# A change to a kernel

A Trainium2 kernel in Tile. Each change is traced through the code before it is run; then its result is given, and at the end why.

## The inputs

From the reference program:

~~~python
D_MODEL = 1024
BATCH = 1
SEQ = 2048
DEPTH = 1
N_HEADS = 16
N_KV_HEADS = 4
HEAD_DIM = 64
ATTN_WIDTH = N_HEADS * HEAD_DIM
KV_WIDTH = N_KV_HEADS * HEAD_DIM
WINDOW = 128
BLOCK = 128
REL_BUCKETS = 32
REL_MAX_DIST = 128
NEG_INF = -1e30
HYENA_WIDTH = 1024
HYENA_ORDER = 2
SHORT_CONV = 3
FILTER_EMB = 33
FILTER_HIDDEN = 64
DECAY_FAST = 0.3
DECAY_SLOW = 1.5
DECAY_TARGET = 1e-2
N_BRANCHES = 2
SPLIT_SIZES = (ATTN_WIDTH, KV_WIDTH, KV_WIDTH, ATTN_WIDTH,
               (HYENA_ORDER + 1) * HYENA_WIDTH, HYENA_WIDTH, N_BRANCHES * D_MODEL)
IN_COLS = ATTN_WIDTH + 2 * KV_WIDTH + ATTN_WIDTH + (HYENA_ORDER + 1) * HYENA_WIDTH + HYENA_WIDTH + N_BRANCHES * D_MODEL
DEEPNORM_ALPHA = (2 * DEPTH) ** 0.25
DEEPNORM_BETA = (8 * DEPTH) ** -0.25
LN_EPS = 1e-5
kernel_name = "hybrid_swa_hyena_deepnorm_encoder"
_drawn_inputs = setup_inputs
def setup_inputs(seed: int = 0) -> dict:
    key = jax.random.key(seed)
    ks = jax.random.split(key, 24)
    f32 = jnp.float32
    nrm = lambda k, shape, sc: jax.random.normal(k, shape, f32) * sc
    L_ = DEPTH
    C3 = (HYENA_ORDER + 1) * HYENA_WIDTH
    return {
        "x": nrm(ks[0], (BATCH, SEQ, D_MODEL), 1.0),
        "w_in": nrm(ks[1], (L_, D_MODEL, IN_COLS), D_MODEL ** -0.5),
        "rel_bias": nrm(ks[2], (REL_BUCKETS, N_HEADS), 0.5),
        "attn_sink": nrm(ks[3], (L_, N_HEADS), 0.5),
        "conv_w": nrm(ks[4], (L_, SHORT_CONV, C3), SHORT_CONV ** -0.5),
        "conv_b": nrm(ks[5], (L_, C3), 0.01),
        "filt_w1": nrm(ks[6], (L_, FILTER_EMB, FILTER_HIDDEN), FILTER_EMB ** -0.5),
        "filt_b1": nrm(ks[7], (L_, FILTER_HIDDEN), 0.1),
        "filt_w2": nrm(ks[8], (L_, FILTER_HIDDEN, FILTER_HIDDEN), FILTER_HIDDEN ** -0.5),
        "filt_b2": nrm(ks[9], (L_, FILTER_HIDDEN), 0.1),
        "filt_w3": nrm(ks[10], (L_, FILTER_HIDDEN, FILTER_HIDDEN), FILTER_HIDDEN ** -0.5),
        "filt_b3": nrm(ks[11], (L_, FILTER_HIDDEN), 0.1),
        "filt_w4": nrm(ks[12], (L_, FILTER_HIDDEN, 2 * HYENA_WIDTH), 0.05 * FILTER_HIDDEN ** -0.5),
        "filt_freq": 1.0 + nrm(ks[13], (L_, FILTER_HIDDEN), 0.05),
        "hyena_skip": nrm(ks[14], (L_, HYENA_WIDTH), 1.0),
        "w_branch_attn": nrm(ks[15], (L_, ATTN_WIDTH, D_MODEL), DEEPNORM_BETA * ATTN_WIDTH ** -0.5),
        "w_branch_hyena": nrm(ks[16], (L_, HYENA_WIDTH, D_MODEL), DEEPNORM_BETA * HYENA_WIDTH ** -0.5),
        "w_out": nrm(ks[17], (L_, D_MODEL, D_MODEL), DEEPNORM_BETA * D_MODEL ** -0.5),
        "ln_g": 1.0 + nrm(ks[18], (L_, D_MODEL), 0.01),
        "ln_b": nrm(ks[19], (L_, D_MODEL), 0.01),
    }
def setup_inputs(seed=0):
    import zlib
    import numpy as np
    out = dict(_drawn_inputs(seed))
    spreads = {}
    factors = {'rel_bias': 8.0,
     'attn_sink': 8.0,
     'conv_b': 31.504,
     'filt_b1': 8.0,
     'filt_b2': 7.515,
     'filt_b3': 7.564,
     'filt_freq': 8.0,
     'w_branch_attn': 4.906,
     'ln_g': 33.704,
     'ln_b': 32.981}
    for name, (base, spread) in spreads.items():
        noise = np.random.default_rng([zlib.crc32(name.encode()), seed]).standard_normal(out[name].shape)
        drawn = base * np.exp(spread * noise) if base else spread * noise
        out[name] = __import__('jax').numpy.asarray(drawn.astype(out[name].dtype))
    for name, factor in factors.items():
        out[name] = (out[name] * factor).astype(out[name].dtype)
    return out
~~~

## The kernel

This version passes the check below. Parts that the changes do not touch are left out, as marked.

~~~python
import math
from contextlib import ExitStack
import concourse.bass as bass
import concourse.tile as tile
from concourse import mybir
from concourse._compat import with_exitstack
F32 = mybir.dt.float32
F32R = mybir.dt.float32r
AF = mybir.ActivationFunctionType
ALU = mybir.AluOpType
AX = mybir.AxisListType
P = 128
S = 2048
D = 1024
NH = 16
NKV = 4
HD = 64
KT = 8
NCH = 4
CH = 512
NBLK = 16
T_Q, T_K, T_V, T_AG, T_HY, T_HG, T_BR = 0, 8, 10, 12, 20, 44, 52
FILL_N, FILL_A, FILL_GAP, FILL_B, AY = 10, 0.52, 0.09, 0.31, 6
W_RING = 5
PRE = 2
LAST = (0.98, 0.99)
BR_AT = (range(6, 16, 2), range(0, 16, 2))
PARTS = ((0.5, 0.5, 1.0), (0.5, 0.5, 1.0))
BIGN = ("A11", "A12", "S2", "S1")
XOPS = ("A11", "A12", "S2", "S1", "S3", "A22", "S4")
XOP = dict(M1="A11", M2="A12", M3="S4", M4="A22", M5="S1", M6="S2", M7="S3")
WOP = dict(M1="B11", M2="B21", M3="B22", M4="T4", M5="T1", M6="T2", M7="T3")
TDEF = dict(T1=("B12", "B11"), T2=("B22", "T1"), T3=("B22", "B12"), T4=("B21", "T2"))
ACC = dict(M1=("Y", True), M2=("X", True), M3=("Z", False), M4=("Y", False), M5=("Z", True),
           M6=("Y", False), M7=("Y", False))
ALPHA = 2.0 ** 0.25
LN_EPS = 1e-5
MAGIC = 12582912.0
# ... lines 39 to 42 left out
def hybrid_layer_kernel(ctx: ExitStack, tc: tile.TileContext, a: dict, out: bass.AP):
    nc = tc.nc
    mm = nc.tensor.matmul
    def mmo(*args, **kw):
        tc.keep_in_program_order(nc.tensor.matmul(*args, **kw))
    def split(hi, lo, src, eng=None):
        nc.scalar.copy(out=hi, in_=src)
        return (eng or nc.vector).tensor_tensor(out=lo, in0=src, in1=hi.bitcast(F32), op=ALU.subtract)
    def raw_dma(o, i):
        nc.sync.dma_start(out=o.bitcast(F32), in_=i.bitcast(F32))
    dram = ctx.enter_context(tc.tile_pool(name="dram", bufs=1, space=bass.MemoryType.DRAM))
    const = ctx.enter_context(tc.tile_pool(name="const", bufs=1))
    ps = ctx.enter_context(tc.tile_pool(name="ps", bufs=1, space=bass.MemoryType.PSUM, reuse_waits="tile"))
# ... lines 56 to 58 left out
    def bank(k):
        if k in rota:
            turn[k] += 1
            k = rota[k][turn[k] % len(rota[k])]
        return ps.tile([P, CH], F32, name="ps_" + k, bufs=banks[k])
    zth_d = dram.tile([S, D], F32R, name="zth_d")
    ztl_d = dram.tile([S, D], F32R, name="ztl_d")
    xg_d = dram.tile([KT, P, S], F32R, name="xg_d")
    ag_d = dram.tile([KT, P, S], F32, name="ag_d")
    br_d = dram.tile([16, P, S], F32, name="br_d")
    ya_d = dram.tile([KT, P, S], F32R, name="ya_d")
    at_d = dram.tile([KT, P, S], F32, name="at_d")
    kk_d = dram.tile([NKV, P, S], F32R, name="kk_d")
    vv_d = dram.tile([NKV, P, NBLK, P], F32R, name="vv_d")
    zk_d = dram.tile([P, 32, 2, 2, CH], F32R, name="zk_d")
    gc_d = [dram.tile([P, 32, CH], F32R, name=f"gc_d{g}") for g in range(2)]
    s2_d = dram.tile([P, 32, 4, P], F32R, name="s2_d")
    ib_d = dram.tile([P, 2, 2, P], F32R, name="ib_d")
    yc_d = dram.tile([S, D], F32, name="yc_d")
    vec_d = dram.tile([NH, 512], F32, name="vec_d")
    rep_d = dram.tile([NH, P, 512], F32, name="rep_d")
    q_d = dram.tile([KT, P, S], F32R, name="q_d")
    xi_d = {n: dram.tile([P, 4, CH], F32R, name="xi_" + n) for n in XOPS}
    h_d = dram.tile([P, 64, 32], F32, name="h_d")
    ident = const.tile([P, P], F32, name="ident")
    sink = const.tile([P, NH], F32, name="sink")
    def transpose(o, i):
        return nc.tensor.transpose(out=o, in_=i, identity=ident)
    def transpose_o(o, i):
        tc.keep_in_program_order(transpose(o, i))
    def pool(name):
        return tc.tile_pool(name=name, bufs=1, reuse_waits="tile")
# ... lines 91 to 93 left out
    big = ctx.enter_context(tc.tile_pool(name="big", bufs=1, side="right", reuse_waits="tile"))
    def big_tiles(n):
        return tuple(big.tile([P, 4, CH], F32R, name=f"x{n}{p}") for p in "hl")
    def load_big(key, engs, stage):
        wh, wl, tiles = [], [], []
        for n in BIGN:
            tiles.append(big_tiles(n))
            for t, w in zip(tiles[-1], (wh, wl)):
                v = t.rearrange("p (a b) c -> p a (b c)", a=2)
                w += [v[:, 0], v[:, 1]]
        yield wh, wl
        for i, (h, l) in enumerate(tiles):
            for k in range(4):
                r = stage()
                nc.sync.dma_start(out=r, in_=a[key][:, 2 * i + k // 2, k % 2 * CH:k % 2 * CH + CH])
                split(h[:, k], l[:, k], r, engs[k % 2])
                yield
    with p1:
        xpool = fx.enter_context(tc.tile_pool(name="xpool", bufs=1, side="right", reuse_waits="tile"))
        wpool = px.enter_context(tc.tile_pool(name="wpool", bufs=1, side="right", reuse_waits="tile"))
        edge = const.tile([P, 24, 2], F32, name="edge")
        gedge = const.tile([P, KT], F32, name="gedge")
        zedge = const.tile([P, KT], F32, name="zedge")
        cw = const.tile([P, 24, 4], F32, name="cw")
        def consts():
            nc.sync.dma_start(out=cw, in_=a["conv"])
            nc.sync.dma_start(out=ident, in_=a["ident"])
            nc.sync.dma_start(out=sink, in_=a["attn_sink"].partition_broadcast(P))
        xops, xparts = {}, {}
        def x_half():
            return xpool.tile([P, 2, CH], F32R, name="xq", bufs=12)
        def alloc_x():
            for n in XOPS:
                parts = [big_tiles(n)] if n in BIGN else [(x_half(), x_half()) for _ in range(2)]
                xparts[n] = parts
                xops[n] = [[t[i][:, k] for t in parts for k in range(4 // len(parts))] for i in range(2)]
        def w_raw():
            return wpool.tile([P, KT, P], F32, name="w_raw", bufs=3)
        def w_tmp():
            return wpool.tile([P, 4, P], F32, name="w_tmp", bufs=3)
        def load_x(p, c, k, dst):
            nc.sync.dma_start(out=dst, in_=a["xT"][:, 2 * p + c, k::4])
        def sums_x(k, r0, r1, tmp, engs):
            def op(i0, i1, f=ALU.subtract):
                o = tmp()
                nc.vector.tensor_tensor(out=o, in0=i0, in1=i1, op=f)
                return o
            s1 = op(r1[:, 0], r1[:, 1], ALU.add)
            s2 = op(s1, r0[:, 0])
            split_x("S2", k, engs[0], s2)
            split_x("S1", k, engs[1], s1)
            s3 = op(r0[:, 0], r1[:, 0])
            split_x("S3", k, engs[2], s3)
            s4 = op(r0[:, 1], s2)
            split_x("A22", k, engs[3], r1[:, 1])
            split_x("S4", k, engs[4], s4)
        def split_x(n, k, e, src):
            h, l = xops[n]
            split(h[k], l[k], src, e)
        def sums_next(k):
            def tmp():
                return hyp[0].tile([P, CH], F32, name="xs", bufs=7)
            def op(o, i0, i1, f=ALU.subtract):
                nc.vector.tensor_tensor(out=o, in0=i0, in1=i1, op=f)
                return o
            def put(n, t):
                nc.sync.dma_start(out=xi_d[n][:, k].bitcast(F32), in_=t)
            r = {}
            for c, h in ((1, 0), (1, 1), (0, 0), (0, 1)):
                r[c, h] = tmp()
                nc.sync.dma_start(out=r[c, h], in_=a["xT"][:, 2 + c, k + 4 * h])
            s1 = op(tmp(), r[1, 0], r[1, 1], ALU.add)
            put("S1", s1)
            put("A22", r[1, 1])
            s2 = op(tmp(), s1, r[0, 0])
            put("S2", s2)
            put("A11", r[0, 0])
            put("S3", op(r[1, 0], r[0, 0], r[1, 0]))
            put("A12", r[0, 1])
            put("S4", op(s2, r[0, 1], s2))
        class Unit:
            def __init__(self, t0, t1, dst, done):
                self.t, self.dst, self.done = (t0, t1), dst, done
                self.raw, self.ops, self.tmp = None, {}, {}
            def load(self):
                if self.raw is None:
                    self.raw = [w_raw() for _ in range(2)]
                    for r, t in zip(self.raw, self.t):
                        nc.sync.dma_start(out=r, in_=a["w_in"][t])
            def src(self, n):
                if n[0] == "B":
                    return self.raw[int(n[2]) - 1][:, 4 * int(n[1]) - 4:4 * int(n[1])]
                if n not in self.tmp:
                    i0, i1 = (self.src(x) for x in TDEF[n])
                    self.tmp[n] = w_tmp()
                    w_sum[0].tensor_tensor(out=self.tmp[n], in0=i0, in1=i1, op=ALU.subtract)
                return self.tmp[n]
            def prep(self, m):
                self.load()
                v = self.src(WOP[m])
                h = wpool.tile([P, 4, P], F32R, name="w_h", bufs=W_RING)
                l = wpool.tile([P, 4, P], F32R, name="w_l", bufs=W_RING)
                last_split[:] = [split(h, l, v, nc.gpsimd)]
                self.ops[m] = h, l
        last_split = []
        w_sum = [nc.vector]
        nunit = [0]
        def stream(units, mmf, look=4, first=None):
            seq, prev = [], None
            for u in units + [None]:
                if prev:
                    seq += [(prev, m) for m in ("M2", "M6", "M5", "M7")]
                if u:
                    u.par = nunit[0] % 2
                    nunit[0] += 1
                    u.o = {}
                    seq.append((u, "M1"))
                if prev:
                    seq += [(prev, "M4"), (prev, "M3")]
# ... lines 213 to 240 left out
        def finish(u, m, o):
            def keep(n):
                u.tmp[n] = wpool.tile([P, CH], F32, name=n)
                nc.scalar.copy(out=u.tmp[n], in_=o)
            def add(ti, c, src, n):
                d = u.dst(ti, c)
                nc.vector.tensor_tensor(out=d, in0=src, in1=u.tmp.pop(n), op=ALU.add)
                u.done(ti, c, d)
            if m == "M1":
                keep("u1")
            elif m == "M2":
                add(0, 0, o, "u1")
            elif m == "M6":
                keep("u2")
            elif m == "M7":
                keep("u3")
                add(1, 1, u.o["Z"], "u3")
            elif m == "M4":
                d = u.dst(0, 1)
                nc.scalar.copy(out=d, in_=o)
                u.done(0, 1, d)
            elif m == "M3":
                add(1, 0, o, "u2")
        def run(gen):
            for _ in gen:
                pass
        def write_z(tp, q, j):
            zh = hyp[0].tile([P, 4, P], F32R, name="zh", bufs=2)
            zl = hyp[0].tile([P, 4, P], F32R, name="zl", bufs=2)
            split(zh, zl, tp.rearrange("p (i c) -> p i c", i=4))
            for t_, d_ in ((zh, zth_d), (zl, ztl_d)):
                raw_dma(d_[q * CH:(q + 1) * CH, j * P:(j + 1) * P].rearrange("(i p) c -> p i c", p=P), t_)
        hyp = [None]
        zh_v = zth_d.rearrange("(n m) c -> n m c", m=64)
        zl_v = ztl_d.rearrange("(n m) c -> n m c", m=64)
        def load_s1z(pl):
            s1z = pl.tile([P, 2, P], F32R, name="s1z")
            nc.gpsimd.dma_start(out=s1z, in_=a["c_s1z"])
            return s1z
        def z_pairs(fl, s1z, g, p0):
            gs = slice(g * CH, (g + 1) * CH)
            zt = fl.tile([P, 2, CH], F32R, name="zt", bufs=2)
            for b in range(2):
                for part, v in enumerate((zh_v, zl_v)):
                    r0 = b * 64 + part * 32
                    raw_dma(zt[r0:r0 + 32], v[:, 2 * p0 + b:2 * p0 + b + 3:2, gs])
            for i in range(2):
                o = bank("a")
                mm(o, s1z[:, 0], zt[:, i], start=True, stop=False)
                mm(o, s1z[:, 1], zt[:, i], start=False, stop=True)
                zo = fl.tile([P, CH], F32, name="zo", bufs=2)
# ... lines 292 to 295 left out
        def hy_stage(p):
            base = 1024 * p
            with pool(f"hy{p}") as hy:
                hyp[0] = hy
                def raw(i):
                    t = hy.tile([P, 1026], F32, name="u", bufs=2) if i < 2 else \
                        hy.tile([P, 1025], F32, name="cv", bufs=3)
                    return t[:, 0:1024].rearrange("p (a c) -> p a c", a=2)
                def new_u(t):
                    u = hy.tile([P, 1026], F32, name="u", bufs=2)
                    if p == 0:
                        nc.gpsimd.memset(u[:, 0:2], 0.0)
                    else:
                        nc.gpsimd.tensor_copy(out=u[:, 0:2], in_=edge[:, t])
                    return u
                def conv(t, u):
                    y = hy.tile([P, 1025], F32, name="cv", bufs=3)
                    if p == 0:
                        nc.gpsimd.tensor_copy(out=edge[:, t], in_=u[:, 1024:1026])
                        nc.gpsimd.memset(y[:, 0:1], 0.0)
                    i0 = 1 - p
                    nc.scalar.activation(out=y[:, i0:1025], in_=u[:, i0 + 1:1026], func=AF.Identity,
                                         scale=cw[:, t, 1:2], bias=cw[:, t, 3:4])
                    for n, hi in ((0, 1025), (2, 1024)):
                        nc.vector.scalar_tensor_tensor(out=y[:, i0:hi], in0=u[:, i0 + n:hi + n],
                                                       scalar=cw[:, t, n:n + 1], in1=y[:, i0:hi],
                                                       op0=ALU.mult, op1=ALU.add)
                    return y
                def z_unit(j):
                    ts, us, ys, cnt = (8 + j, 16 + j), {}, {}, [0, 0]
                    def dst(ti, c):
                        if ti not in us:
                            us[ti] = new_u(ts[ti])
                        return us[ti][:, 2 + c * CH:2 + c * CH + CH]
                    def done(ti, c, d):
# ... lines 331 to 338 left out
                        if p == 1:
                            nc.gpsimd.tensor_copy(out=zedge[:, j:j + 1], in_=z[:, 0:1])
                        for q in range(2):
                            tp = bank("b")
# ... lines 343 to 346 left out
                        if p == 1 and j % 4 == 3:
                            tp = bank("b")
                            transpose(tp[0:4, 0:P], zedge[:, j - 3:j + 1])
                            zh = hy.tile([P, 4, P], F32R, name="zh", bufs=2)[0:4, 0]
                            zl = hy.tile([P, 4, P], F32R, name="zl", bufs=2)[0:4, 0]
                            split(zh, zl, tp[0:4, 0:P])
                            for t_, d_ in ((zh, zth_d), (zl, ztl_d)):
                                raw_dma(d_[1023, (j - 3) * P:(j + 1) * P].rearrange("(i c) -> i c", c=P), t_)
                        if p == 0:
                            with tc.issue_after(last_split[0].ins):
                                j4 = slice(4 * j, 4 * j + 4)
                                nc.gpsimd.dma_start(out=s2_d[:, j4], in_=a["c_s2"][:, j4])
                                if j == 0:
                                    nc.gpsimd.dma_start(out=ib_d, in_=a["c_ib"])
                            if 1 <= j <= 4:
                                sums_next(j - 1)
                    return Unit(T_HY + ts[0], T_HY + ts[1], dst, done)
                def g_unit(j):
                    us, gs, x0, cnt = {}, {}, {}, [0, 0]
                    def dst(ti, c):
                        if ti == 0:
                            if 0 not in us:
                                us[0] = new_u(j)
                            return us[0][:, 2 + c * CH:2 + c * CH + CH]
                        gs[c] = hy.tile([P, CH], F32, name="gate", bufs=2)
                        return gs[c]
                    def done(ti, c, d):
# ... lines 374 to 381 left out
                        for c in range(2):
                            xs = x[:, 1 + c * CH:1 + c * CH + CH]
                            nc.vector.tensor_tensor(out=xs, in0=xs, in1=gs[c], op=ALU.mult)
                        if p == 0:
                            nc.gpsimd.tensor_copy(out=gedge[:, j:j + 1], in_=gs[1][:, CH - 1:CH])
                            nc.sync.dma_start(out=xg_d[j, :, 0:1023].bitcast(F32), in_=x[:, 1:1024])
                        else:
                            nc.gpsimd.tensor_tensor(out=x[:, 0:1], in0=x[:, 0:1], in1=gedge[:, j:j + 1],
                                                    op=ALU.mult)
                            nc.sync.dma_start(out=xg_d[j, :, 1023:2048].bitcast(F32), in_=x)
# ... lines 392 to 396 left out
                if p == 0:
                    alloc_x()
                    units[0].load()
                    next(g)
                    r0 = [raw(i) for i in range(4)]
                    for k in range(4):
                        load_x(0, 0, k, r0[k])
                    for i, n in enumerate(("A11", "A12")):
                        for k in range(4):
                            split_x(n, k, nc.vector, r0[k][:, i])
                    r1 = []
                    for k in range(4):
                        r1.append(raw(4) if k % 2 == 0 else
                                  w_raw().rearrange("p a c -> p (a c)").rearrange("p (a c) -> p a c", a=2))
                        load_x(0, 1, k, r1[k])
                    consts()
                    for k in range(4):
                        sums_x(k, r0[k], r1[k],
                               lambda: hy.tile([P, CH], F32, name="xs", bufs=7),
                               (nc.vector, nc.vector, nc.gpsimd, nc.gpsimd, nc.gpsimd))
                    run(g)
                else:
                    for _ in range(9 * 84):
                        next(g)
                    s1z = load_s1z(hy)
                    for i in range(16):
                        z_pairs(hy, s1z, 0, 2 * i)
                        for _ in range(36):
                            next(g, None)
                    run(g)
        def ev_dst(pl):
            def dst(ti, c):
                return pl.tile([P, CH], F32, name="ev", bufs=2)
            return dst
        def store_unit(pl, t, d_, i, p, func=None):
            def done(ti, c, d):
                if func is not None:
                    nc.scalar.activation(out=d, in_=d, func=func)
                cc = 2 * p + c
                nc.sync.dma_start(out=d_[i + ti, :, cc * CH:(cc + 1) * CH].bitcast(F32), in_=d)
            return Unit(t, t + 1, ev_dst(pl), done)
        def k_unit(pl, p):
            def done(t, c, d):
                cc = 2 * p + c
                for h in range(2):
                    hr = slice(h * 64, h * 64 + 64)
                    ks = pl.tile([P, CH], F32R, name="ks", bufs=2)
                    nc.scalar.mul(out=ks[0:64], in_=d[hr], mul=0.125)
                    nc.vector.scalar_tensor_tensor(out=ks[64:128], in0=d[hr], scalar=0.125,
                                                   in1=ks[0:64].bitcast(F32), op0=ALU.mult, op1=ALU.subtract)
                    raw_dma(kk_d[2 * t + h, :, cc * CH:(cc + 1) * CH], ks)
            return Unit(T_K, T_K + 1, ev_dst(pl), done)
        def v_unit(pl, p):
            def done(t, c, d):
                cc = 2 * p + c
                tp = bank("c")
                for i in range(4):
                    transpose(tp[:, i * P:(i + 1) * P], d[:, i * P:(i + 1) * P])
                vs = pl.tile([P, 2, 4, 2, HD], F32R, name="vs")
                tpv = tp.rearrange("p (i h d) -> p h i d", i=4, h=2)
                for h in range(2):
                    split(vs[:, h, :, 0], vs[:, h, :, 1], tpv[:, h])
                    raw_dma(vv_d[2 * t + h, :, 4 * cc:4 * cc + 4], vs[:, h].rearrange("p i a d -> p i (a d)"))
            return Unit(T_V, T_V + 1, ev_dst(pl), done)
        def ag_units(pl, p, ts=range(0, KT, 2)):
            return [store_unit(pl, T_AG + t, ag_d, t, p, AF.Silu) for t in ts]
        def q_units(pl, p, ts=range(0, KT, 2)):
            return [store_unit(pl, T_Q + t, q_d, t, p) for t in ts]
        def br_units(pl, p, ts=range(0, 16, 2)):
            return [store_unit(pl, T_BR + t, br_d, t, p) for t in ts]
        def filter_mlp(fl):
            Hv = h_d.rearrange("p a b -> p (a b)")
            fv = fl.tile([P, 4], F32, name="fv")
            nc.sync.dma_start(out=fv, in_=a["filt_vec"])
            w1 = fl.tile([66, P], F32, name="w1")
            w2 = fl.tile([P, P], F32, name="w2")
            w3 = fl.tile([P, P], F32, name="w3")
# ... lines 474 to 476 left out
            for c in range(NCH):
                ft = fl.tile([66, CH], F32, name="ft", bufs=2)
                nc.sync.dma_start(out=ft, in_=a["feat"][:, c * CH:(c + 1) * CH])
                cur = ft
                for l, w in enumerate((w1, w2, w3)):
                    o = bank("a")
                    mm(o, w, cur, start=True, stop=True)
                    y = fl.tile([P, CH], F32, name="sy", bufs=2)
                    k = fl.tile([P, CH], F32, name="sk", bufs=2)
                    nc.vector.tensor_scalar(out=y, in0=o, scalar1=fv[:, l:l + 1], scalar2=fv[:, 3:4],
                                            op0=ALU.add, op1=ALU.mult)
                    nc.vector.tensor_scalar(out=k, in0=y, scalar1=1.0 / (2.0 * math.pi), scalar2=MAGIC,
                                            op0=ALU.mult, op1=ALU.add)
                    nc.vector.tensor_scalar(out=k, in0=k, scalar1=-MAGIC, scalar2=None, op0=ALU.add)
                    for cst in (C1, C2, C3):
                        nc.vector.scalar_tensor_tensor(out=y, in0=k, scalar=-cst, in1=y,
                                                       op0=ALU.mult, op1=ALU.add)
                    nc.vector.tensor_scalar(out=y, in0=y, scalar1=3.1415925, scalar2=-3.1415925,
                                            op0=ALU.min, op1=ALU.max)
                    if l < 2:
                        cur = fl.tile([P, CH], F32, name="sh", bufs=2)
                    else:
                        cur = fl.tile([P, CH], F32, name="H", bufs=2)
                    nc.scalar.activation(out=cur, in_=y, func=AF.Sin)
                nc.sync.dma_start(out=Hv[:, c * CH:(c + 1) * CH], in_=cur)
            rb = fl.tile([32, NH], F32, name="rb")
            nc.sync.dma_start(out=rb, in_=a["rel_bias"])
            oh = fl.tile([32, 512], F32, name="ft", bufs=2)
            nc.sync.dma_start(out=oh, in_=a["onehot"])
            mk = fl.tile([NH, 512], F32, name="sy", bufs=2)
# ... lines 507 to 509 left out
            vec = fl.tile([NH, 512], F32, name="sk", bufs=2)
            nc.vector.tensor_tensor(out=vec, in0=o[0:NH], in1=mk, op=ALU.add)
            nc.sync.dma_start(out=vec_d, in_=vec)
            for h in range(NH):
                nc.sync.dma_start(out=rep_d[h], in_=vec_d[h:h + 1].partition_broadcast(P))
        def filter_setup(fl, wr):
            dl = fl.tile([P, D], F32, name="dl")
            nc.sync.dma_start(out=dl, in_=a["absdelta"].partition_broadcast(P))
            tn = fl.tile([P, 32], F32, name="tn")
            nc.sync.dma_start(out=tn, in_=a["tneg"])
            w4h = fl.tile([P, D], F32R, name="w4h")
            w4l = fl.tile([P, D], F32R, name="w4l")
            for g in range(2):
                gs = slice(g * CH, (g + 1) * CH)
                w4r = wr.tile([P, CH], F32, name="sy", bufs=2)
                nc.sync.dma_start(out=w4r, in_=a["filt_w4"][:, gs])
                split(w4h[:, gs], w4l[:, gs], w4r)
            s1k = fl.tile([P, 2, P], F32R, name="s1k")
            nc.gpsimd.dma_start(out=s1k, in_=a["c_s1k"])
            return dl, tn, w4h, w4l, s1k
        def filter_quads(fl, cs):
            dl, tn, w4h, w4l, s1k = cs
            def filt_quad(q):
                hs = fl.tile([P, 8, 64], F32, name="hs", bufs=2)
                n8 = slice(q * 8, q * 8 + 8)
                nc.gpsimd.memset(hs[0:64, :, 32:64], 0.0)
                nc.gpsimd.memset(hs[64:128, :, 0:32], 0.0)
                nc.sync.dma_start(out=hs[0:64, :, 0:32], in_=h_d[0:64, n8])
                nc.sync.dma_start(out=hs[64:128, :, 32:64], in_=h_d[64:128, n8])
                hh = fl.tile([P, 8, 64], F32R, name="hh")
                hl = fl.tile([P, 8, 64], F32R, name="hl")
                split(hh, hl, hs, nc.gpsimd)
                for i in range(4):
                    pr = q * 4 + i
                    st_h = hh[:, 2 * i:2 * i + 2].rearrange("p a b -> p (a b)")
                    st_l = hl[:, 2 * i:2 * i + 2].rearrange("p a b -> p (a b)")
                    for g in range(2):
# ... lines 547 to 551 left out
                        dc = fl.tile([P, CH], F32, name="dc", bufs=3)
                        nc.scalar.activation(out=dc, in_=dl[:, gs], func=AF.Exp, scale=tn[:, pr:pr + 1])
                        nc.vector.tensor_tensor(out=dc, in0=o, in1=dc, op=ALU.mult)
                        if pr == 0:
                            sk = fl.tile([P, CH], F32, name="ko", bufs=3)
                            nc.sync.dma_start(out=sk[0:1], in_=a["hyena_skip"][:, gs])
                            nc.vector.tensor_tensor(out=dc[0:1], in0=dc[0:1], in1=sk[0:1], op=ALU.add)
                        th = fl.tile([P, CH], F32R, name="th", bufs=3)
                        tl = fl.tile([P, CH], F32R, name="tl", bufs=3)
                        split(th, tl, dc, (nc.vector, nc.gpsimd)[g])
                        o = bank("b")
                        mm(o, s1k[:, 0], th, start=True, stop=False)
                        mm(o, s1k[:, 0], tl, start=False, stop=False)
                        mm(o, s1k[:, 1], th, start=False, stop=True)
                        ko = fl.tile([P, CH], F32, name="ko", bufs=3)
# ... lines 567 to 570 left out
        def attention(p, at, last=None):
            groups = (((0, 2), (3, 4), (5, 6)), ((7, 9), (10, 12), (13, 15)))[p]
            kvt = {}
            def load_kv(kv):
                kt, vt = [], {}
                for g, (b0, b1) in enumerate(groups):
                    k0, k1 = max(b0 - 1, 0), min(b1 + 1, NBLK - 1)
                    k_ = at.tile([P, (k1 - k0 + 1) * P], F32R, name=f"k{g}")
                    raw_dma(k_, kk_d[kv, :, k0 * P:(k1 + 1) * P])
                    kt.append((k0, k_))
                    v0 = b0 - 1 if g == 0 and b0 > 0 else b0
                    v1 = b1 + 1 if g == len(groups) - 1 and b1 < NBLK - 1 else b1
                    v_ = at.tile([P, v1 - v0 + 1, P], F32R, name=f"v{g}")
                    raw_dma(v_, vv_d[kv, :, v0:v1 + 1])
# ... lines 585 to 592 left out
            def take(n):
                n = int(n) - taken[0]
                for _ in range(max(n, 0)):
                    next(fill, None)
                    taken[0] += 1
# ... lines 598 to 600 left out
            def setup(i):
# ... lines 602 to 605 left out
                W = (b1 - b0 + 1) * P
                tok = slice(b0 * P, b0 * P + W)
                if g == 0:
                    if qt % 2 == 0:
                        load_kv(qt // 2)
                    for h in range(2):
                        bias[2 * qt + h] = at.tile([P, 384], F32, name="bias", bufs=3)
                        nc.sync.dma_start(out=bias[2 * qt + h], in_=skew(rep_d, 2 * qt + h))
                qh = at.tile([P, 2, 384], F32R, name="qh", bufs=2)
                ql = at.tile([P, 2, 384], F32R, name="ql", bufs=2)
# ... lines 616 to 618 left out
                ag = at.tile([P, 384], F32, name="ag")
                nc.sync.dma_start(out=ag[:, 0:W], in_=ag_d[qt, :, tok])
                gctx[i] = dict(qt=qt, g=g, b0=b0, b1=b1, ag=ag, tok=tok, W=W, q=(qh, ql))
            def q_split(i, after=None):
# ... lines 623 to 625 left out
                def ops():
                    nc.scalar.copy(out=qh[:, :, 0:W], in_=ql[:, :, 0:W].bitcast(F32))
                    nc.gpsimd.tensor_tensor(out=ql[:, :, 0:W], in0=ql[:, :, 0:W].bitcast(F32),
                                            in1=qh[:, :, 0:W].bitcast(F32), op=ALU.subtract)
                if after is None:
# ... lines 631 to 635 left out
            NS = len(steps)
            stages = [None] * NS
            last_exp = [None]
            def st_qk(s):
# ... lines 640 to 643 left out
                if n == c["b0"]:
                    c["ya"] = u["ya"] = at.tile([P, 384], F32, name="ya")
# ... lines 646 to 649 left out
                W = nk * P
# ... lines 651 to 661 left out
                for h in range(2):
                    sc = scs[h]
                    pb = at.tile([P, 386], F32, name="pb", bufs=4)
                    rm = at.tile([P, 4], F32, name="rm", bufs=6)
# ... lines 666 to 685 left out
            def st_tr(s):
# ... lines 687 to 689 left out
                for s0 in range(0, nk, 2):
# ... lines 691 to 697 left out
                    ph = at.tile([P, CH if s0 == 0 else 256], F32R, name=f"ph{s0}")
                    pl = at.tile([P, CH if s0 == 0 else 256], F32R, name=f"pl{s0}")
# ... lines 700 to 704 left out
            def st_pv(s):
# ... lines 706 to 721 left out
                tmp = at.tile([64, CH], F32, name="tmp")
# ... lines 723 to 730 left out
                if n == b1:
                    W = u["W"]
# ... lines 733 to 741 left out
                def part(x):
                    take(f0 + (total - f0) * min((s + PARTS[p][x]) / NS, 1.0))
# ... lines 744 to 803 left out
        def load_split(pl, src, engs):
            l = pl.tile([P, 2, CH], F32R, name="fl", bufs=4)
            h = pl.tile([P, 2, CH], F32R, name="fh", bufs=4)
            last_ld[:] = [nc.sync.dma_start(out=l.bitcast(F32), in_=src.bitcast(F32))]
            nc.scalar.copy(out=h, in_=l.bitcast(F32))
            for i, e in enumerate(engs):
                e.tensor_tensor(out=l[:, i], in0=l[:, i].bitcast(F32), in1=h[:, i].bitcast(F32),
                                op=ALU.subtract)
            return h, l
        mats = {}
        last_ld = []
        def mat_in(f):
            mats[f] = fa.tile([P, 4, P], F32R, name="mat", bufs=5)
            raw_dma(mats[f], s2_d[:, f])
        def fwd_in(n):
            f, g = divmod(n, 2)
            h, l = x_half(), x_half()
            last_ld[:] = [nc.sync.dma_start(out=l.bitcast(F32), in_=zk_d[:, f, g].bitcast(F32))]
            nc.scalar.copy(out=h, in_=l.bitcast(F32))
            for i in range(2):
                nc.gpsimd.tensor_tensor(out=l[:, i], in0=l[:, i].bitcast(F32), in1=h[:, i].bitcast(F32),
                                        op=ALU.subtract)
            ins[n] = h, l
        def fwd(n, hl):
# ... lines 828 to 835 left out
            k = fa.tile([P, CH], F32, name="ka", bufs=2)
            nc.scalar.copy(out=k, in_=kp)
            t1 = bank("t")
            t2 = fa.tile([P, CH], F32, name="t2", bufs=3)
# ... lines 840 to 846 left out
            yh = fa.tile([P, CH], F32R, name="yh", bufs=4)
            yl = fa.tile([P, CH], F32R, name="yl", bufs=4)
            split(yh, yl, t1)
            return yh, yl
        def inv_a(n, y):
            f, g = divmod(n, 2)
            yh, yl = y
            m = mats[f]
            o = bank("y0")
            mmo(o, m[:, 2], yh, start=True, stop=False)
            mmo(o, m[:, 3], yh, start=False, stop=False)
            mmo(o, m[:, 2], yl, start=False, stop=True)
            go = ff.tile([P, CH], F32, name="go", bufs=4)
            nc.scalar.copy(out=go, in_=o)
            nc.sync.dma_start(out=gc_d[g][:, f].bitcast(F32), in_=go)
# ... lines 862 to 865 left out
        def enter_fft(i):
            nonlocal fa
            if i == 0:
                px.close()
                fa = fx.enter_context(tc.tile_pool(name="fa", bufs=1, side="right", reuse_waits="tile"))
# ... lines 871 to 873 left out
                wg[:] = [load_big("w_branch_attn", (nc.gpsimd, nc.gpsimd),
                                  lambda: fa.tile([P, CH], F32, name="ws", bufs=3))]
# ... lines 876 to 879 left out
        def fft_next(n):
            f = n // 2
            if n + PRE < 64:
                fwd_in(n + PRE)
            if n % 2 and f + 1 < 32:
                mat_in(f + 1)
        with pool("at1") as at:
            attention(1, at, enter_fft)
    with ExitStack() as p2:
        def load_hyena(pl, fb):
            wh = pl.tile([P, KT, D], F32R, name="b0")
            wl = pl.tile([P, KT, D], F32R, name="b1")
            yield [wh[:, k] for k in range(KT)], [wl[:, k] for k in range(KT)]
            for k in range(KT):
                r = fb.tile([P, D], F32, name="wst", bufs=2)
                nc.sync.dma_start(out=r, in_=a["w_branch_hyena"][:, k])
                for n in range(2):
                    ns = slice(n * CH, (n + 1) * CH)
                    split(wh[:, k, ns], wl[:, k, ns], r[:, ns])
                yield
        def branch(wh, wl, yh, yl, dt_, o):
            ds = slice(dt_ * P, (dt_ + 1) * P)
            for k in range(KT):
                mm(o, wh[k][:, ds], yh[:, k], start=k == 0, stop=False)
                mm(o, wh[k][:, ds], yl[:, k], start=False, stop=False)
                mm(o, wl[k][:, ds], yh[:, k], start=False, stop=k == KT - 1)
        with pool("ff") as ff_:
            ff = ff_
            yc_v = yc_d.rearrange("(n m) c -> m n c", m=64)
            def inv_in(fb, n):
                q, g = divmod(n, 2)
                return load_split(fb, gc_d[g][8 * q:8 * q + 8].rearrange("(h a) f c -> (a f) h c", h=2),
                                  (nc.vector, nc.gpsimd))
            def inv_b(fb, n, hl):
                q, g = divmod(n, 2)
                h, l = hl
                o = bank("f")
                for hf in range(2):
                    mmo(o, ib[:, hf, 0], h[:, hf], start=hf == 0, stop=False)
                    mmo(o, ib[:, hf, 1], h[:, hf], start=False, stop=False)
                    mmo(o, ib[:, hf, 0], l[:, hf], start=False, stop=hf == 1)
                go = ff.tile([P, CH], F32, name="go", bufs=4)
                nc.scalar.copy(out=go, in_=o)
                nc.sync.dma_start(out=yc_v[4 * q:4 * q + 4, :, g * CH:(g + 1) * CH], in_=go)
            def ay_in(c, k):
                yl = ff.tile([P, 2, 256], F32R, name="ayl", bufs=AY)
                yh = ff.tile([P, 2, 256], F32R, name="ayh", bufs=AY)
                nc.sync.dma_start(out=yl.bitcast(F32),
                                  in_=ya_d[k:k + 2, :, c * 256:c * 256 + 256].rearrange("k p c -> p k c").bitcast(F32))
                split(yh, yl, yl.bitcast(F32), nc.gpsimd)
                return yh, yl
            def attn_out():
                nxt = [ay_in(0, k) for k in range(0, KT, 2)]
                for c in range(8):
                    cs = slice(c * 256, c * 256 + 256)
                    ys, nxt = nxt, []
                    for d in range(0, KT, 2):
                        g = ff.tile([P, 2, 256], F32, name="ga", bufs=2)
# ... lines 938 to 955 left out
            def drain(frac):
                while drained[0] < frac * 256:
                    next(fill, None)
                    drained[0] += 1
            wah, wal = wa
            ib = ff.tile([P, 2, 2, P], F32R, name="ib")
            raw_dma(ib, ib_d)
            LAG = 3
# ... lines 964 to 974 left out
            bigh = ctx.enter_context(tc.tile_pool(name="bigh", bufs=1, side="right", reuse_waits="tile"))
# ... lines 976 to 988 left out
            fo0 = ctx.enter_context(tc.tile_pool(name="fo0", bufs=1, side="right", reuse_waits="tile"))
            def prep(c, bk="c", tr=transpose, pause=lambda n: None):
                cs = slice(c * 256, c * 256 + 256)
                yh = fo0.tile([P, KT, 256], F32R, name="yh", bufs=2)
                yl = fo0.tile([P, KT, 256], F32R, name="yl", bufs=2)
                ycs = []
                for n in range(2):
                    ks = slice(n * 4, n * 4 + 4)
                    yc = [ff.tile([P, CH], F32, name="go", bufs=4) if c == 0 and n else
                          fo0.tile([P, CH], F32, name="yc", bufs=3) for i in range(2)]
# ... lines 999 to 1004 left out
                for n in range(2):
                    pause(n)
                    yc = ycs[n]
                    for kk in range(4):
# ... lines 1009 to 1012 left out
                        y = fo0.tile([P, 256], F32, name="yp", bufs=2)
# ... lines 1014 to 1018 left out
            with tc.issue_after(last_ld[0].ins):
                wo = load_big("w_out", (nc.gpsimd, nc.vector), lambda: fo0.tile([P, CH], F32, name="yc", bufs=3))
# ... lines 1021 to 1023 left out
        with pool("fo") as fo:
            lng = fo.tile([P, D], F32, name="lng")
            lnb = fo.tile([P, D], F32, name="lnb")
            nc.sync.dma_start(out=lng, in_=a["ln_g"].partition_broadcast(P))
            nc.sync.dma_start(out=lnb, in_=a["ln_b"].partition_broadcast(P))
            eps = fo.tile([P, 1], F32, name="eps")
            nc.vector.memset(eps, LN_EPS)
            br_v = br_d.rearrange("(t d) p s -> p d t s", t=2)
            for c in range(8):
# ... lines 1033 to 1036 left out
                mh = fo.tile([P, KT, 256], F32R, name="mh")
                ml = fo.tile([P, KT, 256], F32R, name="ml")
                for d in range(KT):
                    o = bank("mm")[:, 0:256]
                    branch(wbh, wbl, yh, yl, d, o)
                    g = fo.tile([P, 2, 256], F32, name="ga", bufs=2)
                    nc.sync.dma_start(out=g, in_=br_v[:, d, :, cs])
                    ar = fo.tile([P, 256], F32, name="ar", bufs=2)
# ... lines 1045 to 1050 left out
                for i in range(2):
                    ts = slice(i * P, (i + 1) * P)
                    row = c * 256 + i * P
                    xr = fo.tile([P, D], F32, name="xr", bufs=2)
                    nc.sync.dma_start(out=xr, in_=a["x"][row:row + P])
                    st = fo.tile([P, 2, 6], F32, name="st", bufs=2)
                    mv = fo.tile([P, 2], F32, name="mv", bufs=2)
                    sd = fo.tile([P, 1], F32, name="sd", bufs=2)
# ... lines 1059 to 1079 left out
def skew(rep, h):
    v = rep[h]
    return bass.AP(tensor=v.tensor, offset=v.offset + 127, ap=[[511, P], [1, 384]])
def _round_r(v):
    import numpy as np
    b = np.ascontiguousarray(v, np.float32).view(np.uint32).astype(np.uint64)
    b = (b + 0x7FF + ((b >> 12) & 1)) & 0xFFFFF000
    return b.astype(np.uint32).view(np.float32)
def _pair(m):
    import numpy as np
    hi = _round_r(m.astype(np.float32))
    lo = _round_r((m - hi.astype(np.float64)).astype(np.float32))
    return hi, lo
def _t5_bucket(rel):
    import numpy as np
    half, max_exact = 16, 8
    ret = (rel > 0).astype(np.int32) * half
    n = np.abs(rel)
    n_safe = np.maximum(n, 1).astype(np.float32)
    large = max_exact + (np.log(n_safe / max_exact) / math.log(128 / max_exact)
                         * (half - max_exact)).astype(np.int32)
    large = np.minimum(large, half - 1)
    return (ret + np.where(n < max_exact, n, large)).astype(np.int32)
# ... lines 1103 to 1137 left out
    s2 = [hi, lo]
# ... lines 1139 to 1191 left out
    cv = np.concatenate([np.asarray(i["conv_w"])[0], np.asarray(i["conv_b"])], 0)
    r["conv"] = cv.reshape(4, 24, P).transpose(2, 1, 0)
    def bd(w):
        w = np.asarray(w)[0]
        o = np.zeros((2 * w.shape[0], P), w.dtype)
        o[:w.shape[0], :64] = w
        o[w.shape[0]:, 64:] = w
        return o
# ... lines 1200 to 1211 left out
def kernel(**inputs):
# ... lines 1213 to 1217 left out
    for name, v in arrays.items():
        feeds[f"in_{name}_dram"] = v
        aps[name] = nc.dram_tensor(f"in_{name}_dram", v.shape, mybir.dt.from_np(v.dtype),
                                   kind="ExternalInput").ap()
    out = nc.dram_tensor("out_0_dram", (S, D), F32, kind="ExternalOutput").ap()
# ... lines 1223 to 1227 left out
~~~

## The check

Each version is built for the chip and then run in the instruction-level simulator with its race detector on. The run must end, and the outputs must be finite and agree with the reference within bounds. A version can fail by a data race, a semaphore race, a deadlock, NaN or inf, wrong values, a read of memory that it has not written, or a refusal by the build. The simulator fills memory that was never written with NaN and refuses most reads of bytes that still belong to an earlier tile. Tile gives a tile its slot at its first write; tiles of one tag take their slots in the order in which the code first writes them, while other ready work may be reordered; a deadlock over slots is found when the kernel is built.

## Change 1, to the kernel above

~~~diff
--- before.py
+++ after.py
@@ -133,20 +133,23 @@
             return wpool.tile([P, 4, P], F32, name="w_tmp", bufs=3)
         def load_x(p, c, k, dst):
             nc.sync.dma_start(out=dst, in_=a["xT"][:, 2 * p + c, k::4])
-        def sums_x(k, r0, r1, tmp, engs):
-            def op(i0, i1, f=ALU.subtract):
-                o = tmp()
+        def sums_x(r0, r1, tmp):
+            v, g = nc.vector, nc.gpsimd
+            def op(o, i0, i1, f=ALU.subtract):
                 nc.vector.tensor_tensor(out=o, in0=i0, in1=i1, op=f)
                 return o
-            s1 = op(r1[:, 0], r1[:, 1], ALU.add)
-            s2 = op(s1, r0[:, 0])
-            split_x("S2", k, engs[0], s2)
-            split_x("S1", k, engs[1], s1)
-            s3 = op(r0[:, 0], r1[:, 0])
-            split_x("S3", k, engs[2], s3)
-            s4 = op(r0[:, 1], s2)
-            split_x("A22", k, engs[3], r1[:, 1])
-            split_x("S4", k, engs[4], s4)
+            s2 = []
+            for k in range(4):
+                s1 = op(tmp(), r1[k][:, 0], r1[k][:, 1], ALU.add)
+                s2.append(op(tmp(), s1, r0[k][:, 0]))
+                split_x("S2", k, v, s2[k])
+                split_x("S1", k, v, s1)
+            for k in range(4):
+                split_x("S3", k, v, op(r1[k][:, 0], r0[k][:, 0], r1[k][:, 0]))
+            for k in range(4):
+                split_x("A22", k, (v, g)[k % 2], r1[k][:, 1])
+            for k in range(4):
+                split_x("S4", k, (v, g)[k % 2], op(s2[k], r0[k][:, 1], s2[k]))
         def split_x(n, k, e, src):
             h, l = xops[n]
             split(h[k], l[k], src, e)
@@ -410,10 +413,7 @@
                                   w_raw().rearrange("p a c -> p (a c)").rearrange("p (a c) -> p a c", a=2))
                         load_x(0, 1, k, r1[k])
                     consts()
-                    for k in range(4):
-                        sums_x(k, r0[k], r1[k],
-                               lambda: hy.tile([P, CH], F32, name="xs", bufs=7),
-                               (nc.vector, nc.vector, nc.gpsimd, nc.gpsimd, nc.gpsimd))
+                    sums_x(r0, r1, lambda: hy.tile([P, CH], F32, name="xs", bufs=7))
                     run(g)
                 else:
                     for _ in range(9 * 84):
~~~

### Trace

1. The diff, in order.
 - Hunk 1 gives `sums_x` the signature `(r0, r1, tmp)` and turns its one body per `k` into four loops: S2 and S1, then S3, then A22, then S4. S3 is now computed in place in `r1[k][:, 0]` and S4 in place in `s2[k]`. Tags touched: `xs` (7 bufs), `xq` (12 bufs), the BIGN tiles, and by lifetime `cv`, `u` and `w_raw`.
 - Some low-half subtractions move engine. S3 goes from GpSimd to Vector, and A22 and S4 alternate between Vector and GpSimd.
 - Hunk 2 replaces four calls by one, with the same `xs` tile shape.

2. Values. Old `s3 = op(r0[:, 0], r1[:, 0])` is r0 minus r1. New `op(r1[k][:, 0], r0[k][:, 0], r1[k][:, 0])` has the same in0 and in1. Old `s4 = op(r0[:, 1], s2)` becomes in0=`r0[k][:, 1]`, in1=`s2[k]`, the same difference. S1 and S2 keep their formulas. The algebra is unchanged.

3. Does an in-place write destroy something still wanted? `r1[k][:, 0]` is read by `s1` in the first loop, before the overwrite, and A22 reads only `r1[k][:, 1]`. `s2[k]` is read by `split_x("S2", ...)` in the first loop, then overwritten in the fourth. Output and in1 are exactly the same access pattern, so each element is read where it is written. The Trainium skill's VectorE page confines the overlap trouble to two-port modes with partial overlap, and gives `tensor_tensor` no two-port mode. The read-before-overwrite edges between ScalarE, VectorE and GpSimd are generated from tile accesses, so no race opens.

4. Operand rules. All operands are F32 or F32R in SBUF, [128, 512], starting at partition 0. GpSimd touches no PSUM. Legal.

5. `xs` slots. First writes run s1_0, s2_0, s1_1, s2_1, s1_2, s2_2, s1_3, s2_3, eight tiles for seven slots. The eighth needs one release. s1_0 is finished after `split_x("S1", 0, ...)`, which depends only on S1 tiles with their own tags. Four s2 tiles live to the end, leaving three slots for the s1 tiles, which is enough. `sums_next` takes six per call, later, when the s2 tiles can be released by S4. This tag alone does not block.

6. Where do the raw inputs live? `raw(i)` gives `u` for i < 2 and `cv` with `bufs=3` otherwise.
 - r0[0], r0[1]: `u`, both slots.
 - r0[2], r0[3]: `cv`, first and second.
 - r1[0] = `raw(4)`: `cv`, third.
 - r1[1]: `w_raw`.
 - r1[2] = `raw(4)`: `cv`, fourth tile for three slots.
 - r1[3]: `w_raw`, fourth after the two of `units[0].load()` and r1[1], also three slots.
 So the DMA into r1[2] cannot be placed until one of r0[2], r0[3], r1[0] is released.

7. Old order as a baseline. Call k=0 uses r1[0] for s1, s3 and A22 and nothing after. It needs only r0[0] and r1[0]. After it r1[0] is free and r1[2] can load. Likewise call k=1 frees r1[1] for r1[3].

8. New lifetimes of the three `cv` holders.
 - r0[2]: last reads are S3 for k=2, which reads r0[2][:, 0], and S4 for k=2; s2_2 = s1_2 - r0[2][:, 0] reads it before them. s1_2 is computed from r1[2], so r0[2] cannot be released before r1[2] is loaded.
 - r0[3]: read by s2_3 and by S4 for k=3, after r1[3] has arrived.
 - r1[0]: last read is `split_x("A22", 0, ...)`, in the third loop. Its data need only r1[0].
 Can that A22 split run ahead of the first and second loops' k=2 trips? Other ready work may be reordered, so by data alone yes. The destination tag decides.

9. Destination tiles of A22. `alloc_x` gives S3, A22 and S4 each two parts of (h, l) from `x_half()`, twelve tiles of the one tag `xq`. With `4 // len(parts)` = 2, part 0 holds k=0,1 and part 1 holds k=2,3. First writes in the old code: S3 p0, A22 p0, S4 p0 at k=0, then S3 p1, A22 p1, S4 p1 at k=2. In the new code: S3 p0 (k=0), S3 p1 (k=2), A22 p0 (k=0), A22 p1 (k=2), S4 p0, S4 p1.

10. Question: does having twelve bufs for twelve tiles remove the problem? Space is available for all of them, but tiles of one tag are first written in code order, and a tile takes its slot at that first write. So A22 p0's first write, the ScalarE copy of `split_x("A22", 0, ...)`, must follow S3 p1's first write, the copy of `split_x("S3", 2, ...)`.

11. Following the chain by hand:
 - S3 k=2 needs `r1[2][:, 0]`, so it needs the DMA into r1[2].
 - That DMA needs a `cv` slot.
 - r0[2] waits for s2_2, hence for r1[2] itself.
 - r0[3] waits for S4 k=3, whose tile S4 p1 comes after S3 p1 in `xq`; this too needs r1[2].
 - r1[0] waits for A22 k=0, which waits for S3 p1, which needs r1[2].
 All three holders lead back to the DMA of r1[2]. The cycle is closed.

12. Could the order be that of the tile() calls, making this reading wrong? Then the old code would need S3 p1 before A22 p0 as well and would have the same cycle through r1[0]. The old code passes, so it agrees with the first-write order used in step 10.

13. Could another release break it? Later `cv` tiles, from `conv`, come after r1[2] in the tag and free nothing. The `w_raw` slots belong to another pool and tag. `stream` is partly left out, but it has no accessor that can release r0[2], r0[3] or r1[0]; their remaining readers are all in the printed `sums_x`.

14. The `w_raw` side, briefly. r1[1] is released after A22 k=1, which writes the l and h of A22 p0, held back by the same order. r1[3] might get a slot from unit 0's raw tiles; the left-out part of `stream` hides this. It does not matter to the `cv` cycle.

15. Weighing. Arithmetic, operands, races and `xs` slots hold up. The regrouping moves r1[0]'s last read behind a first write in `xq` that needs r1[2], while r1[2] needs r1[0]'s `cv` slot. It does not depend on timing, so it should be met when the kernel is built. The remaining doubt is whether the tag order binds while `xq` still has free slots. The forecast is a slot deadlock.

Verdict before the run: it deadlocks (chance of passing: 21 in 100).

### Result

The version deadlocked.

~~~text
DeadlockException: Deadlock detected!
Tile cv_179 (needed by I-180, InstDMACopy from kernel.py::135) is waiting for a slot of tag 'cv' (without tag= or offset=, a tile's tag is its name) of pool 'hy0' (bufs=3); all of that tag's slots are held by cv_153, cv_154, cv_175.
Tile w_raw_271 (needed by I-273, InstDMACopy from kernel.py::185) is waiting for a slot of tag 'w_raw' (without tag= or offset=, a tile's tag is its name) of pool 'wpool' (bufs=3); all of that tag's slots are held by w_raw_128, w_raw_177, w_raw_181.
Tile u_466 (needed by I-467, InstMemset from kernel.py::310) is waiting for a slot of tag 'u' (without tag= or offset=, a tile's tag is its name) of pool 'hy0' (bufs=2); all of that tag's slots are held by u_288, u_346.
If the tiles on a line above must be live at the same time, raise bufs= for their tag or give some of them another tag.
  line 1223, in kernel: with tile.TileContext(nc, schedule_with_timeline_sim=True) as tc:
~~~

## Trying a fix

Step 11 found it: `cv_179` is r1[2], and `cv_153`, `cv_154`, `cv_175` are r0[2], r0[3], r1[0]. The separate S3 and A22 loops set it off; the `w_raw_271` and `u_466` lines look downstream. The repair must let r1[0] retire before S3's second `xq` part.

~~~diff
--- before.py
+++ after.py
@@ -147,5 +147,4 @@
             for k in range(4):
                 split_x("S3", k, v, op(r1[k][:, 0], r0[k][:, 0], r1[k][:, 0]))
-            for k in range(4):
                 split_x("A22", k, (v, g)[k % 2], r1[k][:, 1])
             for k in range(4):
~~~

With one loop for S3 and A22, `xq` is first written S3 part 0, A22 part 0, S3 part 1, A22 part 1, then S4. Every reader of r1[0] now needs only k=0 data, so its `cv` slot passes to r1[2]; r1[1] frees its `w_raw` slot likewise. No tile is added, and eight `xs` tiles still fit seven slots. The left-out part of `stream` could hide another wait, but a pass is likely. Chance of passing: 87 in 100.

The patched version passed the check.

The run confirms that merging the two loops removes the deadlock; the patched version was not run on a chip. The patch cures the fault and keeps the in-place sums and the engine choices. It gives up finishing all of S3 before A22. The try's sentence "The repair must let r1[0] retire" is too strong: r1[2] could instead be given storage outside `cv`.

## Why change 1 failed

The rule that decides is the check's: tiles of one tag are first written in the order of the code, even where the tag has free slots. The kernel before the change wrote A22 for k=0 ahead of S3 for k=2, so the last reader of r1[0] never stood behind data that needed its slot. The message prints the held slots, not the `xq` edge.

On a chip. The build stops while the instructions are being ordered, so no program exists and nothing reaches a chip.

The trace in hindsight. Steps 9 and 10 decided it, and the cycle that step 11 draws from them stands.

Step 11 is false on one holder: "r0[3] waits for S4 k=3, whose tile S4 p1 comes after S3 p1". The last read of r0[3] is `op(s2[k], r0[k][:, 1], s2[k])`, which writes `xs`, not `xq`; it is held through s1 and s2 for k=3, ordered behind s1 for k=2.

Step 14's open point is answered by the message: `w_raw_181`, likely r1[3], holds a slot. Step 15's doubt, whether tag order binds with `xq` slots free, is settled in favour of binding by the last run: the patched version changes the order of S3 and A22 and no count of slots, and it passed.

To carry over. When per-k work is regrouped into one loop per result, list for each slot holder its readers and the tags that they first-write. Check that at least one holder can be released: no earlier first write of those tags may need data still waiting for a slot of the holder's tag, even where the tags that the readers write have free slots.
